# A change to a kernel

A Trainium2 kernel in raw Bass. Each change is traced through the code before it is run; then its result is given, and at the end why.

## The inputs

From the reference program:

~~~python
D_MODEL = 1024
BATCH = 1
SEQ = 256
DEPTH = 2
MIX_WIDTH = D_MODEL
HEAD_DIM = 64
DA_WIDTH = MIX_WIDTH // 2
DA_HEADS = DA_WIDTH // (2 * HEAD_DIM)
SB_WIDTH = MIX_WIDTH - DA_WIDTH
SB_HEADS = SB_WIDTH // HEAD_DIM
ROPE_DIM = HEAD_DIM // 4
ROPE_THETA = 500000.0
Q_BLOCK = 128
N_GROUPS = 4
EXPERTS_PER_GROUP = 8
N_EXPERTS = N_GROUPS * EXPERTS_PER_GROUP
TOP_K_IN_GROUP = 2
EXPERT_FF = D_MODEL // 4
RMS_EPS = 1e-6
PROJ_WIDTH = 3 * DA_WIDTH + 3 * SB_WIDTH
SPLITS = [DA_WIDTH, 2 * DA_WIDTH, 3 * DA_WIDTH, 3 * DA_WIDTH + SB_WIDTH, 3 * DA_WIDTH + 2 * SB_WIDTH]
kernel_name = 'hybrid_diffattn_stickbreak_hmoe'
_drawn_inputs = setup_inputs
def setup_inputs(seed: int = 0) -> dict:
    key = jax.random.key(seed)
    ks = jax.random.split(key, 20)
    L, D = DEPTH, D_MODEL
    f32 = jnp.float32
    def normal(k, shape, scale):
        return jax.random.normal(k, shape, f32) * scale
    def gain(k, shape):
        return 1.0 + 0.02 * jax.random.normal(k, shape, f32)
    return {
        'x': normal(ks[0], (BATCH, SEQ, D), 1.0),
        'norm1_g': gain(ks[1], (L, D)),
        'w_in': normal(ks[2], (L, D, PROJ_WIDTH), D ** -0.5),
        'q_norm_g': gain(ks[3], (L, HEAD_DIM)),
        'k_norm_g': gain(ks[4], (L, HEAD_DIM)),
        'lambda_q1': normal(ks[5], (L, HEAD_DIM), 0.1),
        'lambda_k1': normal(ks[6], (L, HEAD_DIM), 0.1),
        'lambda_q2': normal(ks[7], (L, HEAD_DIM), 0.1),
        'lambda_k2': normal(ks[8], (L, HEAD_DIM), 0.1),
        'da_out_g': gain(ks[9], (L, 2 * HEAD_DIM)),
        'sb_out_g': gain(ks[10], (L, HEAD_DIM)),
        'w_out': normal(ks[11], (L, MIX_WIDTH, D), MIX_WIDTH ** -0.5),
        'norm2_g': gain(ks[12], (L, D)),
        'w_router_group': normal(ks[13], (L, D, N_GROUPS), D ** -0.5),
        'b_router_group': normal(ks[14], (L, N_GROUPS), 0.01),
        'w_router_expert': normal(ks[15], (L, D, N_EXPERTS), D ** -0.5),
        'b_router_expert': normal(ks[16], (L, N_EXPERTS), 0.01),
        'w_gate': normal(ks[17], (L, N_EXPERTS, D, EXPERT_FF), D ** -0.5),
        'w_up': normal(ks[18], (L, N_EXPERTS, D, EXPERT_FF), D ** -0.5),
        'w_down': normal(ks[19], (L, N_EXPERTS, EXPERT_FF, D), EXPERT_FF ** -0.5),
    }
def setup_inputs(seed=0):
    import zlib
    import numpy as np
    out = dict(_drawn_inputs(seed))
    spreads = {}
    factors = {'da_out_g': 2.68,
     'b_router_group': 7.639,
     'b_router_expert': 9.212,
     'sb_out_g': 3.746,
     'norm2_g': 3.092}
    for name, (base, spread) in spreads.items():
        noise = np.random.default_rng([zlib.crc32(name.encode()), seed]).standard_normal(out[name].shape)
        drawn = base * np.exp(spread * noise) if base else spread * noise
        out[name] = jnp.asarray(drawn.astype(out[name].dtype))
    for name, factor in factors.items():
        out[name] = (out[name] * factor).astype(out[name].dtype)
    return out
~~~

## The kernel

This version passes the check below. Parts that the changes do not touch are left out, as marked.

~~~python
import math
from contextlib import ExitStack
import concourse.bass as bass
import numpy as np
from concourse import mybir
F32 = mybir.dt.float32
I32 = mybir.dt.int32
ALU = mybir.AluOpType
ACT = mybir.ActivationFunctionType
AX = mybir.AxisListType
P = 128
D = 1024
SEQ = 256
DEPTH = 2
TT = SEQ // P
KC = D // P
HD = 64
PAIRS = 4
HALF = D // 2
GROUPS, PER_GROUP, EXPERTS = 4, 8, 32
FF = D // 4
FC = FF // P
LANES = 4
SLOTS = P // LANES
ROUNDS = SEQ // SLOTS
SETS = EXPERTS // LANES
LATE = SETS - 2
ROPE = HD // 8
ROPE_THETA = 500000.0
EPS = 1e-6
SCALE = HD ** -0.5
NEG = -1e30
# ... lines 33 to 46 left out
PROJ_BANK = [(4, 5), (6, 7), (4, 5), (6, 7), (4, 5), (4, 5)]
QKT_BANK = [(0, 1), (2, 3), (2, 3), (0, 1)]
DAS_BANK = [(0, 1), (2, 3), (0, 1)]
DAT_BANK = [6, 7, 6]
SB_BANK = [0, 1, 6, 7, 2, 3]
DAO_BANK = [2, 3]
SBO_BANK = [4, 5]
OT_BANK = [(0, 1), (6, 7)]
OP_BANK = [(2, 4), (3, 5)]
SC_BANK = [(4, 5), (6, 7)]
C_ID, C_GE, C_LT, C_ONE, C_MQ, C_MS, C_IOTA, C_REV, C_OFF, C_COS, C_SIN, C_END = np.cumsum(
# ... lines 58 to 76 left out
def decoder(nc, const, x, norm1_g, w_in, q_norm_g, k_norm_g, lambda_q1, lambda_k1, lambda_q2, lambda_k2,
            da_out_g, sb_out_g, w_out, norm2_g, w_router_group, b_router_group, w_router_expert,
            b_router_expert, w_gate, w_up, w_down, out):
    with ExitStack() as ctx:
        def sb(name, shape, dt=F32):
            return ctx.enter_context(nc.sbuf_tensor(name, shape, dt))
        def sem(name):
            return ctx.enter_context(nc.semaphore(name))
        wbuf = sb("wbuf", [P, SLOTS_W * SLOT])
        x_sb = sb("x_sb", [P, TT, D])
        xn = sb("xn", [P, TT, D])
        hTbuf = sb("hTbuf", [P, KC * SEQ])
        qkT = sb("qkT", [P, 4 * PAIRS * SEQ])
# ... lines 90 to 96 stand in the diff
        dag = sb("dag", [P, 2 * HD])
# ... lines 98 to 104 stand in the diff
        dmax = sb("dmax", [P, 3, 8])
        dsum = sb("dsum", [P, 3, 8])
        oss = sb("oss", [P, TT, 24])
        lg = sb("lg", [P, TT, GROUPS + EXPERTS])
        rs = sb("rs", [P, 8, TT])
        r4 = sb("r4", [P, 4, TT, GROUPS])
        rg4 = sb("rg4", [P, 4, TT * GROUPS])
        em = sb("em", [P, TT, EXPERTS])
        ev = sb("ev", [P, TT, EXPERTS])
        oh1 = sb("oh1", [P, TT, EXPERTS])
        oh2 = sb("oh2", [P, TT, EXPERTS])
        asg = sb("asg", [P, TT + 1, EXPERTS])
        wgt = sb("wgt", [P, TT, EXPERTS + LANES])
        pos = sb("pos", [P, TT, EXPERTS + LANES])
        posg = sb("posg", [P, TT, LANES])
        wgg = sb("wgg", [P, TT, LANES])
        cntf = sb("cntf", [P, SETS])
# ... lines 122 to 129 left out
        tri_lt = cst[:, C_LT:C_ONE]
        ones = cst[:, C_ONE:C_MQ]
        def over(ap, n):
            return ap.unsqueeze(1).broadcast_to([P, n, ap.shape[1]])
        hT = hTbuf[:, :].rearrange("p (k t) -> p k t", k=KC)
# ... lines 135 to 167 left out
        ps = [ctx.enter_context(nc.psum_tensor(f"bank{i}", [P, HALF], F32)) for i in range(8)]
        first_half, more_half = slice(0, FF), slice(FF, 2 * FF)
        SELW_BANK, ACT_BANK = 6, 7
        FIRST_GU, MORE_GU = 2, 3
        FIRST_DN, MORE_DN = (4, 5), (2, 3)
        zeros_ready = sem("zeros_ready")
        ident_in, const_in = sem("ident_in"), sem("const_in")
        x_in = [sem(f"x_in{t}") for t in range(TT)]
        g1_in = [sem(f"g1_in{l}") for l in range(DEPTH)]
        gains_in = [sem(f"gains_in{l}") for l in range(DEPTH)]
        par_in = [sem(f"par_in{l}") for l in range(DEPTH)]
        block_in = [sem(f"block_in{i}") for i in range(IN_BLOCKS + 2)]
        block0_rest_in = sem("block0_rest_in")
        gu_in, dn_in = [sem(f"gu_in{p}") for p in range(2)], sem("dn_in")
        out_done = sem("out_done")
        norm_r = sem("norm_r")
        hT_ps, hT_d, hT_a = sem("hT_ps"), sem("hT_d"), sem("hT_a")
        proj_ps, proj_out, gu_used = sem("proj_ps"), sem("proj_out"), sem("gu_used")
        qk_ss, qk_r, qk_normed = sem("qk_ss"), sem("qk_r"), sem("qk_normed")
        qkT_ps, qkT_d, qkT_a = sem("qkT_ps"), sem("qkT_d"), sem("qkT_a")
        lam_dot, lam_exp = sem("lam_dot"), sem("lam_exp")
        da_ps, da_max, da_exp, da_mix = sem("da_ps"), sem("da_max"), sem("da_exp"), sem("da_mix")
        daT_ps, daT_out, o_ps = sem("daT_ps"), sem("daT_out"), sem("o_ps")
        sb_ps, sb_abs, sb_ln, sb_sp = sem("sb_ps"), sem("sb_abs"), sem("sb_ln"), sem("sb_sp")
        sb_cum, sb_arg, sb_a = sem("sb_cum"), sem("sb_arg"), sem("sb_a")
# ... lines 193 to 201 stand in the diff
        x_first, x_more, x_moe, x_done = sem("x_first"), sem("x_more"), sem("x_moe"), sem("x_done")
        dn_used = sem("dn_used")
        def bcast(v, n):
            return v.unsqueeze(0).broadcast_to([P, n])
        def gain1(l):
            return norm1_g[l].rearrange("(p k) -> p k", k=KC)
        def gains(l):
            yield qkg[:, 0, :], bcast(q_norm_g[l], HD)
            yield qkg[:, 1, :], bcast(k_norm_g[l], HD)
            for n, v in enumerate((lambda_q1, lambda_k1, lambda_q2, lambda_k2)):
                yield lamv[:, n, :], bcast(v[l], HD)
        N_GAINS = 6 * 16
# ... lines 214 to 226 stand in the diff
        def counter(eng, name):
            c = eng.alloc_register(name)
            eng.reg_mov(c, 0)
            return c
        def further_rounds(eng, most, begun, one):
            with eng.If(most > SLOTS):
# ... lines 233 to 236 left out
                eng.drain()
        block = ctx.enter_context(nc.Block())
        @block.sync
        def _(sp_):
            def load_half(l, i, half):
                w, c = (w_in, ORDER[i] * HALF) if i < IN_BLOCKS else (w_out, (i - IN_BLOCKS) * HALF)
                src = w[l, :, c:c + HALF].rearrange("(p k) c -> p k c" if i < IN_BLOCKS else "(k p) c -> p k c", p=P)
                sp_.dma_start(slot(BLOCK_SLOT[i][half]).rearrange("p (k c) -> p k c", c=HALF),
                              src[:, half * KC // 2:(half + 1) * KC // 2, :])\
                   .then_inc(block0_rest_in if i == 0 and half else block_in[i], 16)
# ... lines 247 to 250 left out
            def load_gate(l, g, j):
                at = GATE_SLOT[g % 2][j]
                sp_.dma_start(slot(at), w_gate_e[set_at[g] * LANES + (l * EXPERTS + j)]).then_inc(gu_in[g % 2], 16)
            def load_up(l, g, j):
                at = UP_SLOT[g % 2][j]
                sp_.dma_start(slot(at), w_up_e[set_at[g] * LANES + (l * EXPERTS + j)]).then_inc(gu_in[g % 2], 16)
            def load_down(l, g, j):
                sp_.dma_start(slot(DOWN_SLOT[j]), w_down_e[set_at[g] * LANES + (l * EXPERTS + j)]).then_inc(dn_in, 16)
# ... lines 259 to 294 left out
            def load_further_sets(l):
                sp_.wait_ge(routed, l + 1)
# ... lines 297 to 321 left out
            sp_.dma_start(x_sb[:, 0, :], x[0, 0:P, :]).then_inc(x_in[0], 16)
            sp_.dma_start(ident, const[:, C_ID:C_GE]).then_inc(ident_in, 16)
            sp_.dma_start(g1T[:, :], gain1(0)).then_inc(g1_in[0], 16)
            sp_.dma_start(x_sb[:, 1, :], x[0, P:2 * P, :]).then_inc(x_in[1], 16)
            for i in range(IN_BLOCKS):
                load_block(0, i)
                if i == 1:
                    sp_.dma_start(cst[:, C_GE:], const[:, C_GE:]).then_inc(const_in, 16)
                    for dst, src in gains(0):
                        sp_.dma_start(dst, src).then_inc(gains_in[0], 16)
                    for dst, src in params(0):
                        sp_.dma_start(dst, src).then_inc(par_in[0], 16)
# ... lines 334 to 340 left out
            sp_.dma_start(out[0].rearrange("(t p) d -> p t d", p=P), x_sb[:, :, :]).then_inc(out_done, 16)
            sp_.wait_ge(out_done, 16)
        @block.gpsimd
        def _(pool):
            for l in range(1, DEPTH):
                pool.wait_ge(routed, l)
                nc.gpsimd.dma_start(g1T[:, :], gain1(l)).then_inc(g1_in[l], 16)
                for dst, src in gains(l):
                    nc.gpsimd.dma_start(dst, src).then_inc(gains_in[l], 16)
                pool.wait_ge(x_done, l)
                for dst, src in params(l):
                    nc.gpsimd.dma_start(dst, src).then_inc(par_in[l], 16)
        @block.scalar
        def _(act):
            act.preload_act_table_set("natural_log_exp_and_others")
            def scales(out_ap, in_ap, width):
                nc.scalar.activation(out_ap, in_ap, ACT.Ln, bias=EPS, scale=1.0 / width)
                act.drain()
                return nc.scalar.activation(out_ap, out_ap, ACT.Exp, scale=-0.5)
            def norm(l, t):
                nc.scalar.activation(y, x_sb[:, t, :], ACT.Square, accum_out=ssq[:, t:t + 1])
# ... lines 362 to 367 stand in the diff
                    last = nc.scalar.activation(hT[:, 4 + k, t * P:(t + 1) * P], ps[2 * t + 1][:, k * P:(k + 1) * P],
                                                ACT.Copy, scale=gain[:, 4 + k:5 + k])
                last.then_inc(hT_a, 1)
            def proj_tile(l, i, t):
                act.wait_ge(proj_ps, l * 12 + tile_number(i, t))
                if i in (2, 3):
                    act.wait_ge(qkT_ps, l * 8 + 2 * (i - 2) + 2)
                dst = stage[:, i % 2, t, :] if i < 4 else v_sb[:, t, i - 4, :]
                nc.scalar.activation(dst, ps[PROJ_BANK[i][t]][:, :], ACT.Copy, scale=rstd[:, t:t + 1]).then_inc(proj_out, 1)
# ... lines 377 to 386 left out
            def softmax_exp(l, u):
# ... lines 388 to 390 left out
                for e in range(2):
                    for h in range(heads):
                        c = e * heads + h
                        s = s_da[:, u, e, h * keys:(h + 1) * keys]
                        last = nc.scalar.activation(s, s, ACT.Exp, bias=dmax[:, u, c:c + 1],
                                                    accum_out=dsum[:, u, c:c + 1])
                act.drain().then_inc(da_exp, 1)
            def softplus_ln(l, ws):
                for w in ws:
                    n = SB_ORDER.index(w)
                    act.wait_ge(sb_abs, l * 6 + n + 1)
                    nc.scalar.activation(sp[w], sp[w], ACT.Exp)
                act.drain()
                for w in ws:
                    nc.scalar.activation(sp[w], sp[w], ACT.Ln, bias=1.0).then_inc(sb_ln, 1)
            def daT_copy(l, u):
                act.wait_ge(daT_ps, l * 3 + u + 1)
                nc.scalar.copy(aT[u], ps[DAT_BANK[u]][:, :].rearrange("p (b c) -> p b c", b=4)).then_inc(daT_out, 1)
            def break_exp(l, w):
                act.wait_ge(sb_arg, l * 6 + SB_ORDER.index(w) + 1)
                nc.scalar.activation(zm[:, w, :], zm[:, w, :], ACT.Exp).then_inc(sb_a, 1)
            def oT_half(l, t):
                act.wait_ge(oT_ps, l * 4 + 2 * t + 2)
# ... lines 414 to 421 stand in the diff
            def gate(s, n, bank):
                act.wait_ge(s["gu_ps"], n)
                nc.scalar.activation(eg, ps[bank][:, 0:FF], ACT.Exp, scale=-1.0).then_inc(s["gate_exp"], 1)
            def y_copy(s, n, bank, dst):
                act.wait_ge(s["dn1_ps"], n)
                nc.scalar.copy(dst[:, HALF:], ps[bank][:, :]).then_inc(s["y_a"], 1)
            begun = counter(act, "act_begun")
            def expert_set(l, pair, parity):
# ... lines 430 to 442 left out
                act.wait_ge(routed, l + 1)
# ... lines 444 to 453 left out
            for l in range(DEPTH):
# ... lines 455 to 464 left out
                nc.scalar.activation(lams[:, 2:4], lams[:, 0:2], ACT.Exp).then_inc(lam_exp, 1)
# ... lines 466 to 492 left out
                for t in range(TT):
                    act.wait_ge(o_ps, l * TT + t + 1)
                    nc.scalar.activation(osq[:, 2 * t, :], ps[DAO_BANK[t]][:, :], ACT.Square)
                    nc.scalar.activation(osq[:, 2 * t + 1, :], ps[SBO_BANK[t]][:, :], ACT.Square)
                    act.drain().then_inc(o_sq, 1)
                    act.wait_ge(o_ss, l * TT + t + 1)
                    scales(oss[:, t, 12:16], oss[:, t, 0:4], 2 * HD)
                    scales(oss[:, t, 16:24], oss[:, t, 4:12], HD)
                    act.drain().then_inc(o_r, 1)
                    if t == 0:
                        proj_tile(l, 5, 1)
# ... lines 504 to 513 stand in the diff
                nc.scalar.activation(rs[:, 5, :], rs[:, 4, :], ACT.Exp).then_inc(rt_exp, 1)
                gather_copy(first, l * SETS + 1, hgT)
                weights_copy(first, l * SETS + 1, selwT2[0], first_half)
                with act.Fori(0, SETS // 2) as pair:
                    for parity in range(2):
                        expert_set(l, pair, parity)
        @block.vector
        def _(dve):
            V = nc.vector
            gap = dve.drain
            def hT_half(n, t, gain):
# ... lines 525 to 535 stand in the diff
                heads = rows.rearrange("p (h c) -> p h c", c=HD)
                dve.wait_ge(proj_out, l * 12 + 2 * i + 2)
                V.tensor_tensor(sq, rows, rows, ALU.mult)
                gap()
                V.tensor_reduce(hss[:, i * 16:i * 16 + 16], sq.rearrange("p (h c) -> p h c", c=HD),
                                AX.X, ALU.add).then_inc(qk_ss, 1)
                dve.wait_ge(qk_r, l * 2 + i + 1)
                V.tensor_tensor(heads, heads, hr[:, i * 16:i * 16 + 16].unsqueeze(2).broadcast_to([P, 16, HD]), ALU.mult)
                gap()
                V.tensor_tensor(heads, heads, over(qkg[:, i, :], 16), ALU.mult)
                gap()
                for t in range(TT):
                    h = b[:, t, :].rearrange("p (h c) -> p h c", c=HD)
                    first, second = h[:, :, 0:ROPE], h[:, :, ROPE:2 * ROPE]
                    cos = over(cst[:, C_COS + t * ROPE:C_COS + (t + 1) * ROPE], 8)
# ... lines 551 to 557 left out
                for t in range(TT):
# ... lines 559 to 561 left out
                    last = V.tensor_tensor(h[:, :, ROPE:2 * ROPE], part[2], part[3], ALU.add)
# ... lines 563 to 567 left out
            def da_scores(l, u):
# ... lines 569 to 577 left out
                V.tensor_reduce(dmax[:, u, 0:2 * heads], s_da[:, u].rearrange("p e (h c) -> p (e h) c", h=heads),
                                AX.X, ALU.max, negate=True).then_inc(da_max, 1)
# ... lines 580 to 596 left out
            def sb_scores(l, ws):
# ... lines 598 to 605 left out
                for w in ws:
                    V.scalar_tensor_tensor(sp[w], zm[:, w, :], -1.0, zm[:, w, :], ALU.mult, ALU.min).then_inc(sb_abs, 1)
            def sb_softplus(l, ws):
                for w in ws:
                    dve.wait_ge(sb_ln, l * 6 + SB_ORDER.index(w) + 1)
                    V.scalar_tensor_tensor(sp[w], zm[:, w, :], 0.0, sp[w], ALU.max, ALU.add).then_inc(sb_sp, 1)
            def sb_argument(l, w):
                dve.wait_ge(sb_cum, l * 6 + SB_ORDER.index(w) + 1)
                V.tensor_tensor(zm[:, w, :], zm[:, w, :], ps[SB_BANK[w]][:, :], ALU.subtract).then_inc(sb_arg, 1)
# ... lines 615 to 619 left out
            def select_slots(s, rank, sel):
# ... lines 621 to 624 left out
                gap().then_inc(s["sel_ready"], 1)
            def select_weights(s, weight, sel, selw):
# ... lines 627 to 630 left out
                gap().then_inc(s["selw_ready"], 1)
            def columns_of(g):
                kept = dve.value_load(which[0:1, bass.ds(SETS - g, 1)], min_val=int(BIG) - SETS + 1, max_val=int(BIG))
                return (int(BIG) - kept) * LANES
            def columns(at):
                for t in range(TT):
                    V.tensor_copy(posg[:, t, :], pos[:, t, bass.ds(at, LANES)])
                    V.tensor_copy(wgg[:, t, :], wgt[:, t, bass.ds(at, LANES)])
                gap()
            def select(s, r, sel, selw):
                if r is not None:
                    V.tensor_tensor(posg[:, :, :], posg[:, :, :],
                                    cst[:, bass.ds(r + C_OFF, 1)].unsqueeze(2).broadcast_to([P, TT, LANES]), ALU.subtract)
                    gap()
# ... lines 645 to 652 stand in the diff
                gap()
                V.reciprocal(rg, rg)
                gap()
                V.tensor_tensor(tg, ps[bank][:, 0:FF], rg, ALU.mult)
                gap()
                V.tensor_tensor(dst.rearrange("p (c f) -> p f c", c=FC),
                                ps[bank][:, FF:2 * FF].rearrange("p (f c) -> p f c", c=FC),
                                tg.rearrange("p (f c) -> p f c", c=FC), ALU.mult).then_inc(s["act_out"], 1)
            def act_copy(s, n, half, dst):
                dve.wait_ge(s["actT_ps"], n)
                V.tensor_copy(dst.rearrange("p c s -> p (c s)"), ps[ACT_BANK][:, half]).then_inc(s["actT_out"], 1)
            def y_copy(s, n, bank, dst):
                dve.wait_ge(s["dn0_ps"], n)
                V.tensor_copy(dst[:, 0:HALF], ps[bank][:, :]).then_inc(s["y_d"], 1)
            def into_x(s, n):
                for t in range(TT):
                    dve.wait_ge(s[f"sc{t}_ps"], n)
                    for h in range(2):
                        c = slice(h * HALF, (h + 1) * HALF)
                        last = V.tensor_tensor(x_sb[:, t, c], x_sb[:, t, c], ps[SC_BANK[t][h]][:, :], ALU.add)
                return last
            begun = counter(dve, "dve_begun")
            def expert_set(l, pair, parity):
# ... lines 676 to 688 left out
                def following():
                    columns(columns_of(g + 1))
                    dve.wait_ge(first["selwT_ps"], n)
# ... lines 692 to 719 left out
            V.memset(xn[:, 0, 0:P], 0.0).then_inc(zeros_ready, 1)
# ... lines 721 to 724 left out
            for l in range(DEPTH):
# ... lines 726 to 735 left out
                V.tensor_reduce(lams[:, 0:2], prod, AX.X, ALU.add).then_inc(lam_dot, 1)
# ... lines 737 to 752 left out
                sb_scores(l, (0, 1))
                sb_softplus(l, (4, 5))
                sb_scores(l, (2, 3))
                sb_softplus(l, (0, 1))
                sb_softplus(l, (2, 3))
# ... lines 758 to 763 stand in the diff
                    V.tensor_reduce(oss[:, t, 4:12], osq[:, 2 * t + 1, :].rearrange("p (h c) -> p h c", c=HD), AX.X, ALU.add)
                    gap().then_inc(o_ss, 1)
                    dve.wait_ge(o_r, l * TT + t + 1)
                    o_da = xn[:, t, 0:HALF].rearrange("p (h c) -> p h c", c=2 * HD)
                    o_sb = xn[:, t, HALF:].rearrange("p (h c) -> p h c", c=HD)
                    V.tensor_tensor(o_da, ps[DAO_BANK[t]][:, :].rearrange("p (h c) -> p h c", c=2 * HD),
                                    oss[:, t, 12:16].unsqueeze(2).broadcast_to([P, 4, 2 * HD]), ALU.mult)
                    V.tensor_tensor(o_sb, ps[SBO_BANK[t]][:, :].rearrange("p (h c) -> p h c", c=HD),
                                    oss[:, t, 16:24].unsqueeze(2).broadcast_to([P, 8, HD]), ALU.mult)
                    gap()
                    V.scalar_tensor_tensor(o_da, o_da, 1.0 - lam_init, over(dag[:, :], 4), ALU.mult, ALU.mult)
                    V.tensor_tensor(o_sb, o_sb, over(sbg[:, :], 8), ALU.mult)
                    gap().then_inc(o_ready, 1)
                    oT_half(l, t)
                for t in range(TT):
                    for h in range(2):
                        dve.wait_ge(oproj_ps, l * 4 + 2 * t + h + 1)
# ... lines 781 to 853 stand in the diff
                for g in range(2):
                    V.tensor_copy(cnt[:, SETS - g:SETS - g + 1], cntf[:, g:g + 1])
                V.scalar_tensor_tensor(key, cntf[:, 2:], 2 * BIG, rev[:, 2:SETS], ALU.mult, ALU.add)
                V.tensor_tensor(rs[:, 6, :], rs[:, 3, :], rs[:, 5, :], ALU.mult)
                gap()
                for t in range(TT):
                    V.tensor_scalar(wgt[:, t, 0:EXPERTS], oh1[:, t, :], rs[:, 3, t:t + 1], None, ALU.mult)
                gap()
                for t in range(TT):
                    V.scalar_tensor_tensor(wgt[:, t, 0:EXPERTS], oh2[:, t, :], rs[:, 6, t:t + 1], wgt[:, t, 0:EXPERTS],
                                           ALU.mult, ALU.add)
                gap()
                select_weights(first, [wgt[:, t, 0:LANES] for t in range(TT)], sel, selw)
# ... lines 867 to 881 left out
                gap().then_inc(routed, 1)
# ... lines 883 to 888 left out
        def _(pe):
            MM, TR = nc.tensor.matmul, nc.tensor.transpose
            def transpose_x(t):
                for k in range(KC):
                    last = TR(ps[2 * t + k // 4][:, (k % 4) * P:(k % 4 + 1) * P], x_chunked[:, t, k, :], ident)
                    if k % 4 == 3:
                        last.then_inc(hT_ps, 1)
# ... lines 896 to 898 left out
            def proj_tile(l, i, t):
                if t == 0:
                    pe.wait_ge(block_in[i], (l + 1) * (16 if i == 0 else 32))
                if i == 0:
                    pe.wait_ge(hT_d, 2 * l * TT + t + 1)
                    pe.wait_ge(hT_a, 2 * l * TT + t + 1)
# ... lines 905 to 907 left out
                for k in range(KC):
                    if i == 0 and k == KC // 2:
                        pe.wait_ge(block0_rest_in, (l + 1) * 16)
                    last = MM(ps[PROJ_BANK[i][t]][:, :], hT[:, k, t * P:(t + 1) * P], block_rows(i, k),
                              start=(k == 0), stop=(k == KC - 1))
                last.then_inc(proj_ps, 1)
# ... lines 914 to 916 left out
            def transpose_qk(l, i):
# ... lines 918 to 921 left out
                if i == 0:
                    pe.wait_ge(hT_a, 2 * l * TT + TT)
                    pe.wait_ge(hT_d, 2 * l * TT + TT)
                if i >= 2:
                    pe.wait_ge(da_max, l * 3 + i)
                for t in range(TT):
                    for a in range(PAIRS):
                        last = TR(ps[QKT_BANK[i][t]][:, a * P:(a + 1) * P], stage[:, i % 2, t, a * P:(a + 1) * P], ident)
                    last.then_inc(qkT_ps, 1)
# ... lines 931 to 954 left out
            def da_transpose(l, u):
                pe.wait_ge(da_mix, l * 3 + u + 1)
                for b in range(4):
                    last = TR(ps[DAT_BANK[u]][:, b * P:(b + 1) * P], s_da[:, u, 0, b * P:(b + 1) * P], ident)
                last.then_inc(daT_ps, 1)
            def cumulate(l, w):
                pe.wait_ge(sb_sp, l * 6 + SB_ORDER.index(w) + 1)
                last = MM(ps[SB_BANK[w]][:, :], tri_ge, sp[w], start=True, stop=(w >= 4))
                if w < 4:
                    last = MM(ps[SB_BANK[w]][:, :].rearrange("p (h q) -> p h q", h=2)[:, :, P:], ones,
                       sp[4 + w % 2][:, (w // 2) * 2 * P:(w // 2 + 1) * 2 * P].rearrange("p (h q) -> p h q", h=2),
                       start=False, stop=True)
                last.then_inc(sb_cum, 1)
            def attend(l, t):
# ... lines 969 to 976 left out
                for hh in range(2 * PAIRS):
# ... lines 978 to 980 left out
                    last = MM(ps[SBO_BANK[t]][:, cols], early[:, t * P:(t + 1) * P], v_sb[:, 0, 1, cols],
                       start=True, stop=(t == 0))
                    if t == 1:
                        last = MM(ps[SBO_BANK[t]][:, cols], zm[:, 4 + e, a * P:(a + 1) * P], v_sb[:, 1, 1, cols],
                           start=False, stop=True)
                last.then_inc(o_ps, 1)
            def transpose_o(l, t):
                pe.wait_ge(o_ready, l * TT + t + 1)
                for k in range(KC):
                    last = TR(ps[OT_BANK[t][k // 4]][:, (k % 4) * P:(k % 4 + 1) * P], xn[:, t, k * P:(k + 1) * P], ident)
                    if k % 4 == 3:
                        last.then_inc(oT_ps, 1)
            def out_proj(l, t, h):
                pe.wait_ge(oT_d, l * TT + t + 1)
                pe.wait_ge(oT_a, l * TT + t + 1)
                i = IN_BLOCKS + h
                pe.wait_ge(block_in[i], (l + 1) * 32)
                for k in range(KC):
# ... lines 999 to 1028 stand in the diff
                    last = TR(ps[SELW_BANK][:, half.start + t * P:half.start + (t + 1) * P], selw[:, t, :], ident)
                last.then_inc(s["selwT_ps"], 1)
            halves = wbuf[:, :].rearrange("p (n k f) -> p n k f", k=KC, f=FF)
            def weights_in(l, pair, parity):
# ... lines 1033 to 1040 stand in the diff
                        MM(ps[bank][j * SLOTS:(j + 1) * SLOTS, :].rearrange("p (a f) -> p a f", a=2),
                           src[:, k, j * SLOTS:(j + 1) * SLOTS], halves[:, gate:up + (1 if step > 0 else -1):step, k, :],
                           start=(k == 0), stop=(k == KC - 1))
                pe.drain().then_inc(s["gu_ps"], 1)
            def transpose_act(s, n, half, src):
                pe.wait_ge(s["act_out"], n)
                for c in range(FC):
                    last = TR(ps[ACT_BANK][:, half.start + c * P:half.start + (c + 1) * P], src[:, c * P:(c + 1) * P], ident)
                last.then_inc(s["actT_ps"], 1)
            def down(s, n, banks, src):
                pe.wait_ge(s["actT_out"], n)
                at = [slot(DOWN_SLOT[j]) for j in range(LANES)]
                for h in range(2):
# ... lines 1054 to 1057 left out
                    pe.drain().then_inc(s[f"dn{h}_ps"], 1)
            def scatter(s, n, weights, src):
                pe.wait_ge(s["selwT_out"], n)
                pe.wait_ge(s["y_d"], n)
                for t in range(TT):
                    for h in range(2):
                        if t == 0 and h == 1:
                            pe.wait_ge(s["y_a"], n)
                        last = MM(ps[SC_BANK[t][h]][:, :], weights[:, t, :], src[:, h * HALF:(h + 1) * HALF], start=True, stop=True)
                    last.then_inc(s[f"sc{t}_ps"], 1)
            begun = counter(pe, "pe_begun")
            def expert_set(l, pair, parity):
                g = pe.snap(pair * 2 + parity)
                n = pe.snap(g + l * SETS + 1)
                def further(m, r):
# ... lines 1073 to 1075 left out
                    pe.wait_ge(first["selwT_out"], n)
                    transpose_weights(more, m, more_half, selw_more)
                    gate_up(more, m, MORE_GU, hgT_more, parity)
                    pe.wait_ge(more["selwT_out"], m)
# ... lines 1080 to 1085 left out
                def following():
                    gather(first, pe.snap(n + 1))
                    pe.wait_ge(x_moe, n)
                    pe.wait_ge(first["selwT_out"], n)
# ... lines 1090 to 1092 left out
                pe.wait_ge(routed, l + 1)
# ... lines 1094 to 1119 left out
            for l in range(DEPTH):
# ... lines 1121 to 1164 left out
                attend(l, 1)
                out_proj(l, 0, 0)
                transpose_o(l, 1)
                out_proj(l, 0, 1)
                out_proj(l, 1, 0)
# ... lines 1170 to 1182 stand in the diff
                    for parity in range(2):
                        expert_set(l, pair, parity)
NAMES = ["x", "norm1_g", "w_in", "q_norm_g", "k_norm_g", "lambda_q1", "lambda_k1", "lambda_q2", "lambda_k2",
         "da_out_g", "sb_out_g", "w_out", "norm2_g", "w_router_group", "b_router_group", "w_router_expert",
         "b_router_expert", "w_gate", "w_up", "w_down"]
def kernel(**inputs):
# ... lines 1189 to 1193 left out
    aps = [nc.dram_tensor(n, a.shape, mybir.dt.from_np(a.dtype), kind="ExternalInput").ap() for n, a in arrays.items()]
    out = nc.dram_tensor("out_0", (1, SEQ, D), F32, kind="ExternalOutput").ap()
    decoder(nc, *aps, out)
    return run_bass_kernel_spmd(nc, [arrays], core_ids=[0]).results[0]["out_0"]
~~~

## The check

Each version is built for the chip and then run in the instruction-level simulator with its race detector on. The run must end, and the outputs must be finite and agree with the reference within bounds. A version can fail by a data race, a semaphore race, a deadlock, NaN or inf, wrong values, a read of memory that it has not written, or a refusal by the build. The simulator fills memory that was never written with NaN and refuses most reads of bytes that still belong to an earlier tile. The race detector takes semaphore waits and drains, with what follows from them, as order. Queue order serves between TensorE's matmuls and transposes, except in the row-tile case below; on another engine it does not order a compute instruction's write after an earlier compute instruction's read, whatever the distance. It also counts as data races, when nothing orders them, two engines on one PSUM bank and 32-partition quadrant, reads included; two matmuls from different row tiles of one tiling mode into one bank and quadrant; and two Pool instructions in which different Q7 cores both read or both write the same 16 partitions, the cores being counted from each operand's start partition. A wait on an engine's compute instruction covers its earlier compute instructions. Most reads of SBUF or PSUM bytes last written under another tensor's name are refused, padding included.

## Change 1, to the kernel above

~~~diff
--- before.py
+++ after.py
@@ -90,7 +90,6 @@
         cst = sb("cst", [P, C_END])
         g1T = sb("g1T", [P, KC])
         g2T = sb("g2T", [P, KC])
-        g2 = sb("g2", [P, D])
         wr = sb("wr", [P, KC, GROUPS + EXPERTS])
         br = sb("br", [P, GROUPS + EXPERTS])
         qkg = sb("qkg", [P, 2, HD])
@@ -98,7 +97,7 @@
         sbg = sb("sbg", [P, HD])
         lamv = sb("lamv", [P, 4, HD])
         lams = sb("lams", [P, 4])
-        ssq = sb("ssq", [P, TT])
+        ssq = sb("ssq", [P, TT + 2])
         rstd = sb("rstd", [P, TT])
         hss = sb("hss", [P, 2 * 16])
         hr = sb("hr", [P, 2 * 16])
@@ -193,9 +192,11 @@
         o_sq, o_ss, o_r, o_ready = sem("o_sq"), sem("o_ss"), sem("o_r"), sem("o_ready")
         oT_ps, oT_d, oT_a = sem("oT_ps"), sem("oT_d"), sem("oT_a")
         oproj_ps, x_attn = sem("oproj_ps"), sem("x_attn")
-        lg_ps, rt_diff, rt_exp, rt_asg = sem("lg_ps"), sem("rt_diff"), sem("rt_exp"), sem("rt_asg")
-        pos_ps, routed = sem("pos_ps"), sem("routed")
-        STEPS = ["sel_ready", "selw_ready", "gathered", "selwT_ps", "hg_d", "hg_a", "selwT_out", "gu_ps", "gate_exp",
+        wr_scaled, xn_ready = sem("wr_scaled"), sem("xn_ready")
+        lg_ps, rt_diff, rt_exp = sem("lg_ps"), sem("rt_diff"), sem("rt_exp")
+        rt_first, rt_second, rt_total = sem("rt_first"), sem("rt_second"), sem("rt_total")
+        pos_ps, total_ps, routed = sem("pos_ps"), sem("total_ps"), sem("routed")
+        STEPS = ["sel_ready", "selw_ready", "gathered0", "gathered1", "selwT_ps", "hg_d", "hg_a", "selwT_out", "gu_ps", "gate_exp",
                  "act_out", "actT_ps", "actT_out", "dn0_ps", "dn1_ps", "y_d", "y_a", "sc0_ps", "sc1_ps"]
         first = {n: sem(n) for n in STEPS}
         more = {n: sem("more_" + n) for n in STEPS}
@@ -214,13 +215,12 @@
         def params(l):
             yield dag[:, :], bcast(da_out_g[l], 2 * HD)
             yield sbg[:, :], bcast(sb_out_g[l], HD)
-            yield g2[:, :], bcast(norm2_g[l], D)
             yield g2T[:, :], norm2_g[l].rearrange("(p k) -> p k", k=KC)
             yield wr[:, :, 0:GROUPS], w_router_group[l].rearrange("(p k) n -> p k n", k=KC)
             yield wr[:, :, GROUPS:], w_router_expert[l].rearrange("(p k) n -> p k n", k=KC)
             yield br[:, 0:GROUPS], bcast(b_router_group[l], GROUPS)
             yield br[:, GROUPS:], bcast(b_router_expert[l], EXPERTS)
-        N_PAR = 8 * 16
+        N_PAR = 7 * 16
         w_gate_e = w_gate.rearrange("l e (p k) f -> (l e) p (k f)", k=KC)
         w_up_e = w_up.rearrange("l e (p k) f -> (l e) p (k f)", k=KC)
         w_down_e = w_down.rearrange("l e (p c) d -> (l e) p (c d)", c=FC)
@@ -362,6 +362,27 @@
                 act.drain()
                 scales(rstd[:, t:t + 1], ssq[:, t:t + 1], D)
                 act.drain().then_inc(norm_r, 1)
+            def last_norm(l):
+                act.wait_ge(x_attn, l * 2 * TT + 3)
+                nc.scalar.activation(y[:, 0:HALF], x_sb[:, 1, 0:HALF], ACT.Square, accum_out=ssq[:, 2:3])
+                act.drain()
+                nc.scalar.activation(ssq[:, 3:4], ssq[:, 2:3], ACT.Copy, scale=1.0 / D, bias=EPS)
+                act.wait_ge(x_attn, l * 2 * TT + 4)
+                nc.scalar.activation(y[:, HALF:], x_sb[:, 1, HALF:], ACT.Square, accum_out=ssq[:, 1:2])
+                hT_plain(2 * l + 1, 1)
+                act.drain()
+                nc.scalar.activation(rstd[:, 1:2], ssq[:, 1:2], ACT.Ln, bias=ssq[:, 3:4], scale=1.0 / D)
+                act.drain()
+                nc.scalar.activation(rstd[:, 1:2], rstd[:, 1:2], ACT.Exp, scale=-0.5)
+                act.drain().then_inc(norm_r, 1)
+            def normed(t):
+                nc.scalar.activation(xn[:, t, :].rearrange("p (k c) -> p c k", k=KC),
+                                     x_sb[:, t, :].rearrange("p (c k) -> p c k", k=KC), ACT.Copy,
+                                     scale=rstd[:, t:t + 1]).then_inc(xn_ready, 1)
+            def hT_plain(n, t):
+                act.wait_ge(hT_ps, n * 2 * TT + 2 * t + 2)
+                nc.scalar.copy(hT[:, 4:8, t * P:(t + 1) * P],
+                               ps[2 * t + 1][:, :].rearrange("p (k c) -> p k c", k=4)).then_inc(hT_a, 1)
             def hT_half(n, t, gain):
                 act.wait_ge(hT_ps, n * 2 * TT + 2 * t + 2)
                 for k in range(4):
@@ -414,8 +435,11 @@
                 nc.scalar.copy(hT[:, 4:8, t * P:(t + 1) * P],
                                ps[OT_BANK[t][1]][:, :].rearrange("p (k c) -> p k c", k=4)).then_inc(oT_a, 1)
             def gather_copy(s, n, dst):
-                act.wait_ge(s["gathered"], n)
-                nc.scalar.copy(dst[:, 4:8, :], ps[1][:, :].rearrange("p (k s) -> p k s", k=4)).then_inc(s["hg_a"], 1)
+                act.wait_ge(s["gathered1"], n)
+                for k in range(4):
+                    last = nc.scalar.activation(dst[:, 4 + k, :], ps[1][:, k * P:(k + 1) * P], ACT.Copy,
+                                                scale=g2T[:, 4 + k:5 + k])
+                last.then_inc(s["hg_a"], 1)
             def weights_copy(s, n, dst, half):
                 act.wait_ge(s["selwT_ps"], n)
                 nc.scalar.copy(dst.rearrange("p t s -> p (t s)"), ps[SELW_BANK][:, half]).then_inc(s["selwT_out"], 1)
@@ -504,10 +528,12 @@
                         oT_half(l, 0)
                 oT_half(l, 1)
                 act.wait_ge(par_in[l], N_PAR)
-                for t in range(TT):
-                    act.wait_ge(x_attn, l * 2 * TT + 2 * (t + 1))
-                    norm(l, t)
-                    hT_half(2 * l + 1, t, g2T)
+                act.wait_ge(x_attn, l * 2 * TT + 2)
+                norm(l, 0)
+                normed(0)
+                hT_plain(2 * l + 1, 0)
+                last_norm(l)
+                normed(1)
                 act.wait_ge(rt_diff, 2 * l + 1)
                 nc.scalar.activation(r4[:, 1], r4[:, 0], ACT.Exp).then_inc(rt_exp, 1)
                 act.wait_ge(rt_diff, 2 * l + 2)
@@ -525,11 +551,10 @@
                 dve.wait_ge(hT_ps, n * 2 * TT + 2 * t + 1)
                 V.tensor_tensor(hT[:, 0:4, t * P:(t + 1) * P], ps[2 * t][:, :].rearrange("p (k c) -> p k c", k=4),
                                 gain[:, 0:4].unsqueeze(2).broadcast_to([P, 4, P]), ALU.mult).then_inc(hT_d, 1)
-            def normed(l, t):
-                dve.wait_ge(norm_r, 4 * l + 2 + t + 1)
-                V.scalar_tensor_tensor(xn[:, t, :].rearrange("p (k c) -> p c k", k=KC),
-                                       x_sb[:, t, :].rearrange("p (c k) -> p c k", k=KC), rstd[:, t:t + 1],
-                                       g2[:, :].rearrange("p (c k) -> p c k", k=KC), ALU.mult, ALU.mult)
+            def hT_plain(n, t):
+                dve.wait_ge(hT_ps, n * 2 * TT + 2 * t + 1)
+                V.tensor_copy(hT[:, 0:4, t * P:(t + 1) * P],
+                              ps[2 * t][:, :].rearrange("p (k c) -> p k c", k=4)).then_inc(hT_d, 1)
             def qk_norm(l, i):
                 b = stage[:, i, :, :]
                 rows = b.rearrange("p t c -> p (t c)")
@@ -645,8 +670,9 @@
                 select_slots(s, [posg[:, t, :] for t in range(TT)], sel)
                 select_weights(s, [wgg[:, t, :] for t in range(TT)], sel, selw)
             def gather_copy(s, n, dst):
-                dve.wait_ge(s["gathered"], n)
-                V.tensor_copy(dst[:, 0:4, :], ps[0][:, :].rearrange("p (k s) -> p k s", k=4)).then_inc(s["hg_d"], 1)
+                dve.wait_ge(s["gathered0"], n)
+                V.tensor_tensor(dst[:, 0:4, :], ps[0][:, :].rearrange("p (k s) -> p k s", k=4),
+                                g2T[:, 0:4].unsqueeze(2).broadcast_to([P, 4, P]), ALU.mult).then_inc(s["hg_d"], 1)
             def activate(s, n, bank, dst):
                 dve.wait_ge(s["gate_exp"], n)
                 V.tensor_scalar(rg, eg, 1.0, None, ALU.add)
@@ -758,6 +784,8 @@
                 for w in SB_ORDER:
                     sb_argument(l, w)
                 dve.wait_ge(par_in[l], N_PAR)
+                V.tensor_tensor(wr[:, :, :], wr[:, :, :], g2T[:, :].unsqueeze(2).broadcast_to([P, KC, GROUPS + EXPERTS]),
+                                ALU.mult).then_inc(wr_scaled, 1)
                 for t in range(TT):
                     dve.wait_ge(o_sq, l * TT + t + 1)
                     V.tensor_reduce(oss[:, t, 0:4], osq[:, 2 * t, :].rearrange("p (h c) -> p h c", c=2 * HD), AX.X, ALU.add)
@@ -781,73 +809,73 @@
                         c = slice(h * HALF, (h + 1) * HALF)
                         V.tensor_tensor(x_sb[:, t, c], x_sb[:, t, c], ps[OP_BANK[t][h]][:, :], ALU.add).then_inc(x_attn, 1)
                         if t == 1 and h == 0:
-                            hT_half(2 * l + 1, 0, g2T)
-                            normed(l, 0)
-                hT_half(2 * l + 1, 1, g2T)
-                normed(l, 1)
-                dve.wait_ge(lg_ps, l + 1)
-                for t in range(TT):
-                    V.scalar_tensor_tensor(lg[:, t, :], ps[4][:, t * 64:t * 64 + GROUPS + EXPERTS], rstd[:, t:t + 1],
+                            hT_plain(2 * l + 1, 0)
+                hT_plain(2 * l + 1, 1)
+                for t in range(TT):
+                    dve.wait_ge(norm_r, 4 * l + 2 + t + 1)
+                    dve.wait_ge(lg_ps, l * TT + t + 1)
+                    V.scalar_tensor_tensor(lg[:, t, :], ps[4 + t][:, 0:GROUPS + EXPERTS], rstd[:, t:t + 1],
                                            br[:, :], ALU.mult, ALU.add)
                 gap()
-                gl = lg[:, :, 0:GROUPS]
-                el = em[:, :, :].rearrange("p t (g e) -> p (t g) e", g=GROUPS)
-                first_e, second_e, rest_e = [b[:, :, :].rearrange("p t (g e) -> p (t g) e", g=GROUPS) for b in (oh1, oh2, ev)]
-                group = r4[:, 2]
-                group_flat = group.rearrange("p t g -> p (t g)")
+                def grouped(ap):
+                    return ap.rearrange("p t (g e) -> p t g e", g=GROUPS)
+                def each(ap, n):
+                    return ap.unsqueeze(3).broadcast_to([P, TT, GROUPS, n])
+                def wide(ap, n):
+                    return ap.unsqueeze(2).broadcast_to([P, TT, n])
+                gl, el = lg[:, :, 0:GROUPS], grouped(lg[:, :, GROUPS:])
+                group, others = r4[:, 2], r4[:, 3]
+                best, first_at = [rg4[:, n, :].rearrange("p (t g) -> p t g", t=TT) for n in (0, 1)]
                 rev = cst[:, C_REV:C_OFF]
-                def each(ap, n):
-                    return ap.unsqueeze(2).broadcast_to([P, ap.shape[1], n])
-                V.tensor_copy(em[:, :, :], lg[:, :, GROUPS:])
                 V.tensor_reduce(rs[:, 0, :], gl, AX.X, ALU.max)
-                gap()
-                V.tensor_reduce(rg4[:, 0, :], el, AX.X, ALU.max)
-                V.tensor_tensor(r4[:, 0], gl, each(rs[:, 0, :], GROUPS), ALU.subtract).then_inc(rt_diff, 1)
-                V.tensor_tensor(group, gl, each(rs[:, 0, :], GROUPS), ALU.is_equal)
-                gap()
-                V.tensor_tensor(first_e, el, each(rg4[:, 0, :], PER_GROUP), ALU.is_equal)
-                V.tensor_tensor(group, group, over(rev[:, 0:GROUPS], TT), ALU.mult)
-                gap()
-                V.tensor_tensor(first_e, first_e, over(rev[:, 0:PER_GROUP], TT * GROUPS), ALU.mult)
+                V.tensor_reduce(best, el, AX.X, ALU.max)
+                gap()
+                for t in range(TT):
+                    V.scalar_tensor_tensor(group[:, t, :], gl[:, t, :], rs[:, 0, t:t + 1], rev[:, 0:GROUPS],
+                                           ALU.is_equal, ALU.mult)
+                V.tensor_tensor(grouped(oh1[:, :, :]), el, each(best, PER_GROUP), ALU.is_equal)
+                gap()
                 V.tensor_reduce(rs[:, 7, :], group, AX.X, ALU.max)
-                gap()
-                V.tensor_reduce(rg4[:, 1, :], first_e, AX.X, ALU.max)
-                V.tensor_tensor(group, group, each(rs[:, 7, :], GROUPS), ALU.is_equal)
-                gap()
-                V.tensor_tensor(first_e, first_e, each(rg4[:, 1, :], PER_GROUP), ALU.is_equal)
-                gap()
-                V.scalar_tensor_tensor(rest_e, first_e, 3 * NEG, el, ALU.mult, ALU.add)
-                gap()
-                V.tensor_reduce(rg4[:, 2, :], rest_e, AX.X, ALU.max)
-                gap()
-                V.tensor_tensor(second_e, rest_e, each(rg4[:, 2, :], PER_GROUP), ALU.is_equal)
-                V.tensor_tensor(rg4[:, 3, :], rg4[:, 2, :], rg4[:, 0, :], ALU.subtract)
-                gap()
-                V.tensor_tensor(second_e, second_e, over(rev[:, 0:PER_GROUP], TT * GROUPS), ALU.mult)
-                V.tensor_tensor(r4[:, 3], rg4[:, 3, :].rearrange("p (t g) -> p t g", t=TT), group, ALU.mult)
-                V.tensor_tensor(first_e, first_e, each(group_flat, PER_GROUP), ALU.mult)
-                gap()
-                V.tensor_reduce(rg4[:, 1, :], second_e, AX.X, ALU.max)
-                V.tensor_reduce(rs[:, 4, :], r4[:, 3], AX.X, ALU.add).then_inc(rt_diff, 1)
-                gap()
-                V.tensor_tensor(second_e, second_e, each(rg4[:, 1, :], PER_GROUP), ALU.is_equal)
-                gap()
-                V.tensor_tensor(second_e, second_e, each(group_flat, PER_GROUP), ALU.mult)
-                gap()
+                V.tensor_tensor(oh1[:, :, :].rearrange("p t (g e) -> p (t g) e", g=GROUPS),
+                                oh1[:, :, :].rearrange("p t (g e) -> p (t g) e", g=GROUPS),
+                                over(rev[:, 0:PER_GROUP], TT * GROUPS), ALU.mult)
+                V.tensor_tensor(r4[:, 0], gl, wide(rs[:, 0, :], GROUPS), ALU.subtract).then_inc(rt_diff, 1)
+                gap()
+                V.tensor_tensor(others, group, wide(rs[:, 7, :], GROUPS), ALU.not_equal)
+                V.tensor_reduce(first_at, grouped(oh1[:, :, :]), AX.X, ALU.max)
+                gap()
+                V.scalar_tensor_tensor(grouped(em[:, :, :]), each(others, PER_GROUP), NEG, el, ALU.mult, ALU.add)
+                V.tensor_tensor(grouped(oh1[:, :, :]), grouped(oh1[:, :, :]), each(first_at, PER_GROUP), ALU.is_equal)
+                V.tensor_tensor(group, group, wide(rs[:, 7, :], GROUPS), ALU.is_equal)
+                gap()
+                V.scalar_tensor_tensor(ev[:, :, :], oh1[:, :, :], 3 * NEG, em[:, :, :], ALU.mult, ALU.add)
+                V.tensor_tensor(grouped(oh1[:, :, :]), grouped(oh1[:, :, :]), each(group, PER_GROUP), ALU.mult)
+                gap().then_inc(rt_first, 1)
+                V.tensor_reduce(rs[:, 2, :], ev[:, :, :], AX.X, ALU.max)
+                V.tensor_reduce(rs[:, 1, :], em[:, :, :], AX.X, ALU.max)
+                gap()
+                for t in range(TT):
+                    V.scalar_tensor_tensor(oh2[:, t, :], ev[:, t, :], rs[:, 2, t:t + 1], rev, ALU.is_equal, ALU.mult)
+                V.tensor_tensor(rs[:, 4, :], rs[:, 2, :], rs[:, 1, :], ALU.subtract).then_inc(rt_diff, 1)
+                gap()
+                V.tensor_reduce(rs[:, 7, :], oh2[:, :, :], AX.X, ALU.max)
+                gap()
+                V.tensor_tensor(oh2[:, :, :], oh2[:, :, :], wide(rs[:, 7, :], EXPERTS), ALU.is_equal)
+                gap().then_inc(rt_second, 1)
                 V.tensor_tensor(asg[:, 0:TT, :], oh1[:, :, :], oh2[:, :, :], ALU.add)
-                gap().then_inc(rt_asg, 1)
-                V.tensor_tensor(asg[:, TT, :], asg[:, 0, :], asg[:, 1, :], ALU.add).then_inc(rt_asg, 1)
                 dve.wait_ge(rt_exp, 2 * l + 2)
                 V.tensor_reduce(rs[:, 3, :], r4[:, 1], AX.X, ALU.add)
                 V.tensor_scalar(rs[:, 6, :], rs[:, 5, :], 1.0, None, ALU.add)
                 gap()
+                V.tensor_tensor(asg[:, TT, :], asg[:, 0, :], asg[:, 1, :], ALU.add).then_inc(rt_total, 1)
                 V.tensor_tensor(rs[:, 3, :], rs[:, 3, :], rs[:, 6, :], ALU.mult)
                 dve.wait_ge(pos_ps, l + 1)
                 V.scalar_tensor_tensor(pos[:, :, 0:EXPERTS], ps[5][:, 0:2 * EXPERTS].rearrange("p (t e) -> p t e", t=TT), 1.0,
                                        asg[:, 0:TT, :], ALU.add, ALU.mult)
                 gap()
                 select_slots(first, [pos[:, t, 0:LANES] for t in range(TT)], sel)
-                V.tensor_reduce(cntf[:, :], ps[5][:, 2 * EXPERTS:3 * EXPERTS].rearrange("p (g j) -> p g j", j=LANES),
+                dve.wait_ge(total_ps, l + 1)
+                V.tensor_reduce(cntf[:, :], ps[6][:, 0:EXPERTS].rearrange("p (g j) -> p g j", j=LANES),
                                 AX.X, ALU.max)
                 V.reciprocal(rs[:, 3, :], rs[:, 3, :])
                 gap()
@@ -999,30 +1027,34 @@
                     last = MM(ps[OP_BANK[t][h]][:, :], hT[:, k, t * P:(t + 1) * P], block_rows(i, k),
                               start=(k == 0), stop=(k == KC - 1))
                 last.then_inc(oproj_ps, 1)
-            def router(l, t):
-                pe.wait_ge(hT_d, (2 * l + 1) * TT + t + 1)
-                pe.wait_ge(hT_a, (2 * l + 1) * TT + t + 1)
-                for k in range(KC):
-                    last = MM(ps[4][:, t * 64:t * 64 + GROUPS + EXPERTS], hT[:, k, t * P:(t + 1) * P], wr[:, k, :],
+            def router(l, t, half):
+                pe.wait_ge(hT_a if half else hT_d, (2 * l + 1) * TT + t + 1)
+                for k in range(half * KC // 2, (half + 1) * KC // 2):
+                    last = MM(ps[4 + t][:, 0:GROUPS + EXPERTS], hT[:, k, t * P:(t + 1) * P], wr[:, k, :],
                               start=(k == 0), stop=(k == KC - 1))
-                if t == TT - 1:
+                if half:
                     last.then_inc(lg_ps, 1)
             def keep_clock(n, operand=ident):
                 for _ in range(n):
                     MM(ps[7][:, 0:P], operand, operand, start=True, stop=True)
             def ranks(l):
-                pe.wait_ge(rt_asg, 2 * l + 1)
-                MM(ps[5][:, 0:TT * EXPERTS], tri_lt, asg[:, 0:TT, :], start=True, stop=False)
-                MM(ps[5][:, EXPERTS:2 * EXPERTS], ones, asg[:, 0, :], start=False, stop=True)
-                pe.wait_ge(rt_asg, 2 * l + 2)
-                MM(ps[5][:, 2 * EXPERTS:3 * EXPERTS], ones, asg[:, TT, :], start=True, stop=True).then_inc(pos_ps, 1)
+                pe.wait_ge(rt_first, l + 1)
+                MM(ps[5][:, 0:TT * EXPERTS], tri_lt, oh1[:, :, :], start=True, stop=False)
+                MM(ps[5][:, EXPERTS:2 * EXPERTS], ones, oh1[:, 0, :], start=False, stop=False)
+                pe.wait_ge(rt_second, l + 1)
+                MM(ps[5][:, 0:TT * EXPERTS], tri_lt, oh2[:, :, :], start=False, stop=False)
+                MM(ps[5][:, EXPERTS:2 * EXPERTS], ones, oh2[:, 0, :], start=False, stop=True).then_inc(pos_ps, 1)
+                pe.wait_ge(rt_total, l + 1)
+                MM(ps[6][:, 0:EXPERTS], ones, asg[:, TT, :], start=True, stop=True).then_inc(total_ps, 1)
             def gather(s, n, sel=sel):
                 pe.wait_ge(s["sel_ready"], n)
                 for k in range(KC):
                     for t in range(TT):
                         last = MM(ps[k // 4][:, (k % 4) * P:(k % 4 + 1) * P], xn[:, t, k * P:(k + 1) * P], sel[:, t, :],
                                   start=(t == 0), stop=(t == TT - 1))
-                last.then_inc(s["gathered"], 1)
+                    if k == KC // 2 - 1:
+                        last.then_inc(s["gathered0"], 1)
+                last.then_inc(s["gathered1"], 1)
             def transpose_weights(s, n, half, selw=selw):
                 pe.wait_ge(s["selw_ready"], n)
                 for t in range(TT):
@@ -1033,8 +1065,9 @@
                 pe.wait_ge(gu_in[parity], pair * 128 + (l * SETS // 2 + 1) * 128)
             def gate_up(s, n, bank, src, parity):
                 pe.wait_ge(s["hg_d"], n)
-                pe.wait_ge(s["hg_a"], n)
                 for k in range(KC):
+                    if k == KC // 2:
+                        pe.wait_ge(s["hg_a"], n)
                     for j in range(LANES):
                         gate, up = GATE_SLOT[parity][j], UP_SLOT[parity][j]
                         step = up - gate
@@ -1170,13 +1203,17 @@
                 pe.wait_ge(x_attn, l * 2 * TT + 2)
                 transpose_x(0)
                 out_proj(l, 1, 1)
+                pe.wait_ge(wr_scaled, l + 1)
+                router(l, 0, 0)
                 pe.wait_ge(x_attn, l * 2 * TT + 4)
                 transpose_x(1)
-                router(l, 0)
-                router(l, 1)
+                router(l, 0, 1)
+                router(l, 1, 0)
+                router(l, 1, 1)
                 keep_clock(12)
                 ranks(l)
                 keep_clock(4)
+                pe.wait_ge(xn_ready, (l + 1) * TT)
                 gather(first, l * SETS + 1)
                 transpose_weights(first, l * SETS + 1, first_half)
                 with pe.Fori(0, SETS // 2) as pair:
~~~

### Trace

1. The hunks in order.
- SBUF: `g2` is removed and `ssq` grows to [P, 4].
- Semaphores: `wr_scaled`, `xn_ready`, `rt_first`, `rt_second`, `rt_total` and `total_ps` are new, `rt_asg` goes, and `gathered` becomes `gathered0`/`gathered1`.
- `params`: seven DMAs, `N_PAR = 7 * 16`.
- ACT: `last_norm`, `normed` and `hT_plain` are new; `gather_copy` scales by `g2T[:, 4+k]`; the main sequence is reordered.
- DVE: `hT_plain` replaces `normed`; `gather_copy` multiplies by `g2T[:, 0:4]`; `wr` is scaled in place; the routing chain over `lg, em, ev, oh1, oh2, r4, rg4, rs, asg` is rewritten; `cntf` comes from bank 6.
- PE: `router(l, t, half)` uses bank 4+t; `ranks` uses banks 5 and 6; `gather` signals twice; `gate_up` waits `hg_a` at k = 4; waits on `wr_scaled` and `xn_ready` are added.

2. Parameters. The yields are dag, sbg, g2T, two for wr and two for br: 7 × 16 = 112 = `N_PAR`. DVE waits `par_in[l]` before reading `wr` and `g2T`, and PE waits `wr_scaled` ≥ l+1 before `router(l, 0, 0)`. Layer 1's loads wait for `x_done` ≥ 1. Could `g2T` still be in use by a layer 0 gather copy then? A copy's `hg_d`/`hg_a` feeds gate_up, then down, scatter and `into_x`. Where `x_done` is incremented is left out, so this rests on that unseen line; nothing printed breaks it.

3. Gain algebra. `xn[:, t, k*128+c] = x[8c+k]*rstd`. Gather puts feature 8c+k on partition c, and `g2T[c, k] = norm2_g[8c+k]`. The gain is thus applied once to the experts, and once to the router through `wr`. The values agree.

4. `last_norm`. In layer 0 `x_attn` reaches 3 after (t=1, h=0) and 4 after (t=1, h=1). ACT reads `x_sb[:, 1, 0:HALF]` at 3, and DVE's remaining write is the other half. `ssq[:, 2:3]` is drained before the Copy makes `ssq2/D + EPS`; the second sum goes to `ssq[:, 1:2]`; a drain precedes the Ln, whose argument is (ssq1+ssq2)/D + EPS. A drain also stands before Exp and before `normed(1)`. `norm_r` rises twice here, matching the DVE wait `4*l + 2 + t + 1`.

5. Can ACT's write of `xn[:, 0]` meet PE's transpose reads of it? `norm(l, 0)` is behind `x_attn` ≥ 4l+2, which follows `oproj_ps` of `out_proj(l, 0, 1)`, issued after `transpose_o(l, 1)`. Both halves of xn have been read. PE's gather waits `xn_ready` ≥ 2(l+1), and ACT increments it twice a layer. Closed.

6. PE banks. `router(l, 0, 0)` writes bank 4, last read by DVE before `x_attn` 4l+2, for which PE has waited. `router(l, 1, 0)` writes bank 5 after `x_attn` 4l+4. DVE does `hT_plain(.., 0)` before waiting for the fourth `oproj_ps`, and `out_proj(l, 1, 1)` does not need the new `hT_d`, so no cycle forms. Transposes go to banks 0 to 3, whose DVE reads are covered by the same waits. `lg_ps` rises once per t, which matches `l * TT + t + 1`.

7. `ranks`. The first matmul has start=True on bank 5 columns 0:64, and three others accumulate there: tri_lt·(oh1+oh2) plus ones·(oh1+oh2) of t=0 on columns 32:64. DVE's lg read of bank 5 precedes `rt_first`. The total goes to bank 6 columns 0:32 and DVE reads it after `total_ps`. The next writer of bank 6 is `transpose_weights`, behind `selw_ready`, which DVE raises after the `cntf` reduce. Closed.

8. Routing chain, start. `rs[:, 0]` and `best` are reduced from `lg` after a gap. Next `group` and `oh1` are written, gap. Then `rs[:, 7]`, `oh1` times rev, and `r4[:, 0]`, gap. Then `others` and `first_at`, gap. Then `em` reads `others` and `el`, while `oh1` and `group` are updated in place. Does anything in that stretch read `oh1` or `group` before another instruction writes it? `em` reads neither; each in-place update is one instruction. Clean.

9. The following stretch, between two gaps:
`V.scalar_tensor_tensor(ev[:, :, :], oh1[:, :, :], 3 * NEG, em[:, :, :], ...)`
`V.tensor_tensor(grouped(oh1[:, :, :]), grouped(oh1[:, :, :]), each(group, PER_GROUP), ALU.mult)`
`gap().then_inc(rt_first, 1)`.
The first instruction reads all 64 columns of `oh1` on 128 partitions. The second writes exactly those bytes. Is there an order between them? Both are on DVE; neither has a semaphore that DVE waits on in between, and the drain comes only after the second. By the check, queue order on an engine other than TensorE does not order a write after an earlier read. This is a write-after-read pair with nothing to order it, in both layers. The removed code had `gap()` directly after its `rest_e` instruction, and wrote `first_e` only later.

10. Is the first pair perhaps protected by the in-place form? That protects an instruction's own read and write; the `ev` read belongs to a different instruction. The suspicion stands.

11. The rest. `rs[:, 2]` and `rs[:, 1]` are reduced, gap, then `oh2` and `rs[:, 4]`. `rs[:, 7]` is rewritten after gaps since its last readers. `asg[:, TT]` has a gap after `asg[:, 0:TT]`. ACT's exponentials meet `rt_diff` 2l+1 and 2l+2. Clean.

12. Operand form of `em`. Its three patterns have three free dims as written. The Trainium skill gives three 3-D patterns for the tensor-tensor layout without immediates, and does not give the limit of the form with an immediate. Each pattern here collapses to at most two free dims: `em` is flat, `others` is (8, 8 at step 0), `el` is (2 at step 36, 32). No refusal follows from the printed lines.

13. Weighing. Values, counts, banks and waits hold. The fault met first, and present on every schedule, is the unordered DVE write of `oh1` after the `ev` instruction's read of it. A refusal over the `em` operand is only possible. The forecast is a data race on `oh1`.

Verdict before the run: it fails with a data race (chance of passing: 8 in 100).

### Result

The version passed the check. It also gave the right result on a Trainium2 chip.

## Why change 1 passed

A near version failed with a data race:

~~~text
PsumBankConflict: PSUM bank conflict (core 0): DVE READ(bank4) and the earlier PE WRITE(bank4) both use PSUM bank 4, partitions 0-31, and nothing orders them: the earlier instruction is PE instruction #322 and engine DVE is only synchronized with PE instructions through #314.
Prior Instruction I-3633 :  PE Matmult out=[dt.float32@bank4_set+64:[[512, 128], [1, 36]]] in=[dt.float32@wr_set+252:[[288, 128], [1, 36]], dt.float32@hTbuf_set+1920:[[2048, 128], [1, 128]]] start_tensor_calc=False stop_tensor_calc=True tile_size=(128, 128) tile_position=(0, 0)  update:S[lg_ps]++1
[cut]
~~~

From that version to this one:

~~~diff
--- before.py
+++ after.py
@@ -815,5 +815,5 @@
                     dve.wait_ge(norm_r, 4 * l + 2 + t + 1)
                     dve.wait_ge(lg_ps, l * TT + t + 1)
-                    V.scalar_tensor_tensor(lg[:, t, :], ps[4][:, t * 64:t * 64 + GROUPS + EXPERTS], rstd[:, t:t + 1],
+                    V.scalar_tensor_tensor(lg[:, t, :], ps[4 + t][:, 0:GROUPS + EXPERTS], rstd[:, t:t + 1],
                                            br[:, :], ALU.mult, ALU.add)
                 gap()
@@ -876,5 +876,5 @@
                 select_slots(first, [pos[:, t, 0:LANES] for t in range(TT)], sel)
                 dve.wait_ge(total_ps, l + 1)
-                V.tensor_reduce(cntf[:, :], ps[5][:, 2 * EXPERTS:3 * EXPERTS].rearrange("p (g j) -> p g j", j=LANES),
+                V.tensor_reduce(cntf[:, :], ps[6][:, 0:EXPERTS].rearrange("p (g j) -> p g j", j=LANES),
                                 AX.X, ALU.max)
                 V.reciprocal(rs[:, 3, :], rs[:, 3, :])
@@ -1031,5 +1031,5 @@
                 pe.wait_ge(hT_a if half else hT_d, (2 * l + 1) * TT + t + 1)
                 for k in range(half * KC // 2, (half + 1) * KC // 2):
-                    last = MM(ps[4][:, t * 64:t * 64 + GROUPS + EXPERTS], hT[:, k, t * P:(t + 1) * P], wr[:, k, :],
+                    last = MM(ps[4 + t][:, 0:GROUPS + EXPERTS], hT[:, k, t * P:(t + 1) * P], wr[:, k, :],
                               start=(k == 0), stop=(k == KC - 1))
                 if half:
@@ -1046,5 +1046,5 @@
                 MM(ps[5][:, EXPERTS:2 * EXPERTS], ones, oh2[:, 0, :], start=False, stop=True).then_inc(pos_ps, 1)
                 pe.wait_ge(rt_total, l + 1)
-                MM(ps[5][:, 2 * EXPERTS:3 * EXPERTS], ones, asg[:, TT, :], start=True, stop=True).then_inc(total_ps, 1)
+                MM(ps[6][:, 0:EXPERTS], ones, asg[:, TT, :], start=True, stop=True).then_inc(total_ps, 1)
             def gather(s, n, sel=sel):
                 pe.wait_ge(s["sel_ready"], n)
~~~

Signals now come earlier and finer, so bank separation is the easiest place to break. DVE reads t=0's logits once `lg_ps` reaches `l * TT + 1`, while PE may still run `router(l, 1, ...)`. `ps[4 + t]` puts those matmuls in bank 5. Bank 5 is free by then: PE has waited `x_attn` ≥ 4l+4, after DVE's last `OP_BANK` read.

The near version kept both tiles in `ps[4]` at `t * 64`. Its message names PE #322, writing bank4+64 and updating `lg_ps`: the last matmul of `router(l, 1, 1)`. DVE was synchronized only through #314, eight matmuls back, which fits the end of `router(l, 0, 1)`. Disjoint columns do not help. The check counts a bank and quadrant, and the PSUM page has the same rule and reports wrong reads on trn2.

The total follows the same rule. `pos_ps` releases DVE's read of bank 5 before the last `ones` matmul, so that matmul goes to `ps[6]`, read after `total_ps`. Its collision in bank 5 is likely but not run: the message stops at bank 4.

The trace in hindsight. The forecast was wrong. Step 9 made a certain race of the `ev` instruction's read of `oh1` and the following in-place `oh1` multiply. The passing version contains exactly that pair, with no drain between, and was not refused. The check's wording on a write after an earlier read supported the step; the result contradicts its use for this pair. Which detector rule spares it is not shown; whether the multiply's own read of the same bytes matters was not tested.

The VectorE page would have given only weak reason to doubt harm on the chip: it describes a pipeline flush after every op but adds that a next op which is not held starts earlier, and these two ops, all at partition 0, are not shown to be held. Its measured same-engine failures are reads after writes, not writes after reads. The chip's right result fits that, though one result proves no ordering guarantee. Step 10's "The suspicion stands" and step 13's "present on every schedule" fall with step 9.

Steps 6 and 7 placed the banks correctly but never asked what PE may still write while DVE reads t=0's logits or `pos`, the question the near version failed.

To carry over. When one completion signal is split so that a reader on another engine starts earlier, list the matmuls still to run after each increment and check that none writes the bank and quadrant being read, whatever the columns, unless PE first waits for a signal that the read precedes. A VectorE write directly after an earlier VectorE read of the same bytes, where the writing instruction itself reads exactly those bytes and overwrites them in place, as with `oh1` here, is not by itself enough for a near-certain forecast of failure.
